# A change to a kernel

A Trainium2 kernel in raw Bass. Each change is traced through the code before it is run; then its result is given, and at the end why.

## The inputs

From the reference program:

~~~python
D_MODEL = 1024
BATCH = 1
SEQ = 512
DEPTH = 1
N_MIXERS = 2
HEAD_DIM = 64
MIX_WIDTH = 3 * D_MODEL // 4
MEM_WIDTH = D_MODEL - MIX_WIDTH
MEM_HEADS = 4
MEM_HEAD_DIM = MEM_WIDTH // MEM_HEADS
MEM_TOKENS = 256
RWKV_HEADS = MIX_WIDTH // HEAD_DIM
DECAY_LORA = 64
ICLR_LORA = 64
GATE_LORA = 128
RWKV_COLS = 3 * MIX_WIDTH + DECAY_LORA + ICLR_LORA + GATE_LORA
RWKV_IN = RWKV_COLS + MEM_WIDTH
DIFF_HEADS = MIX_WIDTH // (2 * HEAD_DIM)
DIFF_IN = 3 * MIX_WIDTH + MEM_WIDTH
D_FF = 4 * D_MODEL
N_RWKV_LAYERS = (DEPTH + N_MIXERS - 1) // N_MIXERS
N_DIFF_LAYERS = DEPTH // N_MIXERS
Q_BLOCK = 128
RMS_EPS = 1e-6
GN_EPS = 64e-5
DEPTH_2 = 2
FOX_HEADS = 8
NSA_HEADS = 8
NSA_KV_GROUPS = 2
NSA_GROUP_SIZE = NSA_HEADS // NSA_KV_GROUPS
CMP_BLOCK = 32
CMP_STRIDE = 16
SLC_BLOCK = 64
N_SELECT = 16
WINDOW = 512
POOL_WINDOWS = (2, 4, 8, 16)
POOL_GROUP = D_MODEL // len(POOL_WINDOWS)
FFN_HIDDEN = -(-8 * D_MODEL // (3 * 256)) * 256
NEG_INF = -1e30
BIG = 1e30
def setup_inputs(seed=0):
    out = dict(first_inputs(seed))
    for name, value in second_inputs(seed + 1).items():
        if name != "x":
            out[name + "_2"] = value
    return out
def setup_inputs(seed=0):
    import zlib
    import numpy as np
    out = dict(_drawn_inputs(seed))
    spreads = {}
    factors = {'mem_norm_g': 8.0,
     'mem_q_norm_g': 8.0,
     'mem_k_norm_g': 8.0,
     'rw_w2': 16.469,
     'rw_a0': 12.544,
     'rw_lnx_b': 44.094,
     'norm_ffn_g': 3.296,
     'rw_k_k': 37.716,
     'rw_k_a': 8.0,
     'rw_lnx_g': 8.0,
     'nsa_cmp_pe_2': 17.749,
     'norm_g_2': 4.953,
     'fox_b_f_2': 4.501,
     'pool_scale_2': 7.909}
    for name, (base, spread) in spreads.items():
        noise = np.random.default_rng([zlib.crc32(name.encode()), seed]).standard_normal(out[name].shape)
        drawn = base * np.exp(spread * noise) if base else spread * noise
        out[name] = jnp.asarray(drawn.astype(out[name].dtype))
    for name, factor in factors.items():
        out[name] = (out[name] * factor).astype(out[name].dtype)
    return out
~~~

## The kernel

This version passes the check below. Parts that the changes do not touch are left out, as marked.

~~~python
from collections import namedtuple
from contextlib import ExitStack
from itertools import product as pairs_of
import concourse.bass as bass
from concourse import mybir
F32 = mybir.dt.float32
F32R = mybir.dt.float32r
ALU = mybir.AluOpType
ACT = mybir.ActivationFunctionType
AX = mybir.AxisListType
P = 128
T = 512
D = 1024
KT = D // P
TT = T // P
M = 256
HD = 64
MIX = 768
PAIRS = MIX // P
LOG_DECAY = 0.6065306597126334
CH = 64
NCH = T // CH
# ... lines 23 to 46 left out
class Kernel:
    def __init__(self, nc, ctx, ins, out):
        self.nc, self.ins, self.out = nc, ins, out
        self.n_blocks, self.given_back = 0, []
        def sb(name, shape):
            return ctx.enter_context(nc.sbuf_tensor(name, shape, F32))
        self.ring = sb("weight_ring", [P, RING, KT * PW])
        self.xT = sb("residual_T", [P, KT, T])
        self.parts_at = -(-nc.sbuf_base // 32) * 32
        self.w_hi = ctx.enter_context(nc.sbuf_tensor("weight_high", [P, RING, KT * PW], F32R))
        self.w_lo = ctx.enter_context(nc.sbuf_tensor("weight_low", [P, RING, KT * PW], F32R))
# ... lines 58 to 64 stand in the diff
        self.pe_T = sb("position_T", [P, 2, 32])
        self.ps = ctx.enter_context(nc.psum_tensor("psum", [P, 8, BANK], F32))
        self.panel_landed = [ctx.enter_context(nc.semaphore(f"panel_landed_{s}")) for s in range(RING)]
        self.panel_high, self.panel_low, self.panel_used = (
            ctx.enter_context(nc.semaphore(f"panel_{s}")) for s in ("high", "low", "used"))
        self.squared, self.counted, self.logged, self.rooted, self.scaled, self.high, self.low = (
            ctx.enter_context(nc.semaphore(f"rows_{s}"))
            for s in ("squared", "counted", "logged", "rooted", "scaled", "high", "low"))
# ... lines 73 to 157 left out
    def split_high(self, act, g0, i, j):
# ... lines 159 to 167 left out
        act.copy(self.w_hi[:, slot, 0:n], self.ring[:, slot, 0:n]).then_inc(self.panel_high, 1)
    def split_low(self, dve, g0, i, j):
# ... lines 170 to 174 left out
        dve.tensor_tensor(self.w_lo[:, slot, 0:n], self.ring[:, slot, 0:n], self.w_hi[:, slot, 0:n],
                          ALU.subtract).then_inc(self.panel_low, 1)
# ... lines 177 to 188 left out
class Phase:
# ... lines 190 to 197 left out
    def sem(self, name):
        self.made.append(self.ctx.enter_context(self.k.nc.semaphore(f"{self.name}_{name}")))
        return self.made[-1]
    def sb(self, name, shape, dtype=F32):
        return self.ctx.enter_context(self.k.nc.sbuf_tensor(f"{self.name}_{name}", shape, dtype))
# ... lines 203 to 216 left out
class Steps:
    def __init__(self, f, name, steps):
        self.sem, self.n, self.at = f.sem(name), len(steps), {s: i for i, s in enumerate(steps)}
# ... lines 220 to 222 left out
    def did(self, name, ins):
        if self.at[name] != self.next % self.n:
            raise ValueError(f"step {name} out of order")
        self.next += 1
        ins.then_inc(self.sem, 1)
    def wait(self, eng, name, rnd, back=0):
        eng.wait_ge(self.sem, self.n * rnd + (self.n * (1 - back) + self.at[name] + 1))
# ... lines 230 to 237 stand in the diff
    both = range(2)
    pe = ["b", "ab", "turn0", "turn1", "k", "x0_1", "x1_1", "turn2", "turn3", "m0_1", "t0_1", "m1_1"]
    for lv in range(2, 6):
# ... lines 241 to 245 left out
    dve = [f"{n}{e}" for n in ("inv_T", "inv_T_eye", "rb", "inv", "aks") for e in both] + ["m0_1", "t0_1", "m1_1"]
# ... lines 247 to 252 left out
class Front:
    def __init__(self, k, f, slab, both, mix, mixed_at):
        self.k, self.f, self.slab, self.both, self.mix = k, f, slab, both, mix
        nc = k.nc
        self.overlay = -(-nc.sbuf_base // 32) * 32
        self.op_hi, self.op_lo = (f.sb(f"operand_{s}", [P, KT, T], F32R) for s in ("high", "low"))
        self.low = f.sb("lora_second", [P, MIX])
        f.sb("spare", [P, 2 * P])
        self.overlay_z = -(-nc.sbuf_base // 32) * 32
        self.z = f.sb("z", [P, 2, T + 1])
# ... lines 263 to 268 stand in the diff
        self.mem_in = both[:, 8:12, :].rearrange("p b t -> p (b t)").rearrange("p (t d) -> p t d", t=2)
        self.x_normed = flat(0, 8).rearrange("p (t d) -> p t d", t=TT)
        self.mem_squares = [flat(8 + 2 * t, 2) for t in range(2)]
        self.q_squares, self.q_rstd = slab[:, 8:10, :], slab[:, 10:12, :]
# ... lines 273 to 275 left out
        self.wide = flat(12, 3)[:, 0:9 * P].rearrange("p (l c) -> p l c", l=9)
        self.vec_a, self.vec_b = slab[0:N_A, 15, 0:P], slab[0:N_B, 15, P:2 * P]
        self.pe_in = slab[0:32, 15, 2 * P:4 * P].rearrange("p (v c) -> p v c", v=2)
        self.lw, self.rate = both[:, 0:PAIRS, :], both[:, PAIRS:2 * PAIRS, :]
        self.q = slab[:, SLAB_Q:SLAB_Q + 2, :]
        self.next_place = self.overlay_z
        self.bh, self.ar, self.ends = f.sb("bh", [P, T]), f.sb("ar", [P, 2, T]), f.sb("ends", [P, NCH - 1])
    def place(self, name, shape):
        at, size = self.next_place, 4
        for n in shape[1:]:
            size *= n
        self.next_place += size
        return self.k.nc.alloc_sbuf_tensor_at(f"scan_{name}", shape, F32, offset=at)
    def banks_free(self, pe, n):
# ... lines 290 to 308 left out
def front(k, t, block, scan):
    nc, ps, ins, f, slab = k.nc, k.ps, k.ins, t.f, t.slab
# ... lines 311 to 315 left out
    heads, scale = 4, HD ** -0.5
    rows_a, rows_rest = vector_rows(k, t)
    groups = [(kind, 2 * i + m) for kind, i in FRONT for m in range(2)]
    moved = [s for s, (kind, b) in enumerate(groups) if kind == "rw" and b < SLAB_Q]
    first_r = groups.index(("rw", 0))
    def sems(*names):
        return [f.sem(n) for n in names]
    x_landed = sems(*(f"x_landed_{i}" for i in range(TT)))
    mem_landed = sems("mem_landed_0", "mem_landed_1")
    rest_landed, low_landed = sems("rest_landed", "low_landed")
    filled, cut, masked, eps_set, zeroed = sems("filled", "cut", "masked", "eps_set", "zeroed")
    x_squared, x_logged, x_rooted, x_scaled, x_turned, x_high, x_low = sems(
        "x_squared", "x_logged", "x_rooted", "x_scaled", "x_turned", "x_high", "x_low")
    gain_landed, gain_turned, gain_copied, rest_turned, rest_copied = sems(
        "gain_landed", "gain_turned", "gain_copied", "rest_turned", "rest_copied")
    mem_squared, mem_logged, mem_rooted, mem_scaled, mem_turned, mem_high, mem_low = sems(
        "mem_squared", "mem_logged", "mem_rooted", "mem_scaled", "mem_turned", "mem_high", "mem_low")
    made, evicted, stepped, shifted = sems("made", "evicted", "stepped", "shifted")
    t.evicted = evicted
    res_turned, res_copied = sems("residual_turned", "residual_copied")
    q_squared, q_summed, q_logged, q_rooted, q_normed = sems("q_squared", "q_summed", "q_logged", "q_rooted", "q_normed")
    k_kept, k_summed, k_logged, k_rooted, k_normed = sems("k_kept", "k_summed", "k_logged", "k_rooted", "k_normed")
    squashed, lora_made, lora_done = sems("squashed", "lora_made", "lora_done")
    scored, topped, negated, exped, inverted, weighed, turned, copied, mixed, placed = sems(
        "scored", "topped", "negated", "exped", "inverted", "weighed", "probs_turned", "probs_copied", "mixed", "placed")
    top, total, inv = (f.sb(s, [P, heads, TT]) for s in ("top", "total", "inverse"))
    scores_at, turn_at, mix_at = ([first_r + n + 2 * h for h in range(heads)] for n in (3, 5, 6))
    half_landed, first_high, first_low = sems("first_panel_half_landed", "first_panel_high", "first_panel_low")
    first_raw, first_hi, first_lo = (w[:, 0, :].rearrange("p (k m) -> p k m", k=KT) for w in (k.ring, k.w_hi, k.w_lo))
    first_parts = ((slice(0, 4), slice(0, P)), (slice(4, KT), slice(0, P)), (slice(0, KT), slice(P, PW)))
    def group_done(eng, s):
        if s % 2:
# ... lines 348 to 351 left out
    def _(sp):
# ... lines 353 to 355 left out
        for n, landed in enumerate((half_landed, k.panel_landed[0])):
# ... lines 357 to 363 left out
        for half, name in enumerate(("rw_w2", "rw_a2")):
# ... lines 365 to 367 left out
    def _(pool):
# ... lines 369 to 374 left out
        def select(n, view, pattern, base, channel, op, fill):
            if n:
                pool.wait_ge(cut, n)
            pool.affine_select(out=view, in_=view, pattern=pattern, compare_op=op, fill=fill, base=base,
                               channel_multiplier=channel).then_inc(cut, 1)
# ... lines 380 to 400 left out
        pool.wait_ge(cut, len(cuts))
# ... lines 402 to 405 left out
        for h in range(heads):
            pool.wait_ge(inverted, h + 1)
            pool.tensor_tensor(t.probs, t.probs, inv[:, h, :].unsqueeze(2).broadcast_to([P, TT, M]), ALU.mult).then_inc(weighed, 1)
# ... lines 409 to 413 left out
    def _(act):
# ... lines 415 to 429 left out
        def first_panel_high(n):
            kts, cols = first_parts[n]
            act.copy(first_hi[:, kts, cols], first_raw[:, kts, cols]).then_inc(first_high if n < 2 else k.panel_high, 1)
# ... lines 433 to 445 left out
        def residual(*kts):
            for kt in kts:
                act.wait_ge(res_turned, kt + 1)
                act.copy(k.xT[:, kt, :], ps[:, 6 + kt % 2, :]).then_inc(res_copied, 1)
# ... lines 450 to 455 left out
        for s, (kind, b) in enumerate(groups):
            bank = ps[:, s % 3, :]
            group_done(act, s)
            if kind == "mem" and b < 2:
                act.copy(k.k_mem[:, b, :], bank[:, 0:M]).then_inc(k_kept, 1)
                act.activation(t.k_squares[:, b, :], bank[:, 0:M], ACT.Square).then_inc(evicted, 1)
            elif kind == "mem":
                act.copy(k.v_mem[:, b - 2, :], bank[:, 0:M]).then_inc(evicted, 1)
            elif b >= SLAB_Q:
                act.copy(slab[:, b, :], bank).then_inc(evicted, 1)
            else:
# ... lines 467 to 471 left out
                act.copy(t.z[:, c % 2, 1:T + 1], bank).then_inc(evicted, 1)
# ... lines 473 to 509 left out
            if s in turn_at:
# ... lines 511 to 514 left out
                act.copy(t.probs_T, ps[:, 6:8, :]).then_inc(copied, 1)
            if s in scores_at:
# ... lines 517 to 520 left out
                for q in range(TT):
                    act.activation(t.probs[:, q, :], ps[:, 4 + q // 2, (q % 2) * M:(q % 2 + 1) * M], ACT.Exp,
                                   bias=top[:, h, q:q + 1], scale=scale, accum_out=total[:, h, q:q + 1]).then_inc(exped, 1)
# ... lines 524 to 532 left out
    def _(dve):
# ... lines 534 to 549 left out
        for kt in range(KT):
            dve.wait_ge(x_high, kt + 1)
            dve.scalar_tensor_tensor(t.op_lo[:, kt, :], ps[:, kt, :], x_gain[:, kt:kt + 1], t.op_hi[:, kt, :],
                                     ALU.mult, ALU.subtract).then_inc(x_low, 1)
# ... lines 554 to 567 left out
        for s, (kind, b) in enumerate(groups):
            if s == 1:
                for kt in range(KT):
                    dve.wait_ge(mem_high, 2 * (kt // 2) + 2)
                    dve.scalar_tensor_tensor(t.mem_lo[:, kt, :], ps[:, 4 + kt // 2, (kt % 2) * M:(kt % 2 + 1) * M],
                                             mem_gain[:, kt:kt + 1], t.mem_hi[:, kt, :], ALU.mult, ALU.subtract).then_inc(mem_low, 1)
# ... lines 574 to 577 left out
            if s in moved:
# ... lines 579 to 581 left out
                if b == 10:
                    dve.wait_ge(turned, heads)
                dve.tensor_tensor(here, z[:, 0:T], z[:, 1:T + 1], ALU.subtract).then_inc(stepped, 1)
# ... lines 585 to 593 left out
            if s in scores_at:
                h = scores_at.index(s)
                dve.wait_ge(scored, h + 1)
                dve.tensor_reduce(top[:, h, :], ps[:, 4:6, :].rearrange("p b (t m) -> p (b t) m", t=2), AX.X, ALU.max)\
                    .then_inc(topped, 1)
                dve.wait_ge(topped, h + 1)
                dve.tensor_scalar(top[:, h, :], top[:, h, :], -scale, None, ALU.mult).then_inc(negated, 1)
            if s - 1 in scores_at:
                h = scores_at.index(s - 1)
                dve.wait_ge(exped, TT * (h + 1))
                dve.reciprocal(inv[:, h, :], total[:, h, :]).then_inc(inverted, 1)
            if s - 1 in mix_at:
                h = mix_at.index(s - 1)
                rows = slice((h % 2) * HD, (h % 2 + 1) * HD)
                dve.wait_ge(mixed, h + 1)
                dve.tensor_copy(slab[rows, SLAB_Q + h // 2, :], ps[rows, 3, :]).then_inc(placed, 1)
            if s == 18:
# ... lines 611 to 616 stand in the diff
            if s == 21:
                scan.unit_key(dve, 0)
                scan.read_key(dve, 0)
            if s == 22:
                scan.against(dve, 0)
            if s == 24:
                scan.bonus(dve, 0)
    @block.tensor
    def _(pe):
        scan.begin_pe(pe)
        pe.wait_ge(cut, 1)
# ... lines 628 to 666 left out
        for s, (kind, b) in enumerate(groups):
# ... lines 668 to 708 left out
            if s == 3:
                residual(2, 3)
                pe.wait_ge(cut, 5)
# ... lines 712 to 743 left out
            if s in mix_at:
# ... lines 745 to 748 left out
                    pe.wait_ge(placed, h)
                for i in range(2):
                    last = pe.matmul(ps[rows, 3, :], k.v_mem[:, i, h * HD:(h + 1) * HD], t.probs_T[:, i, :], start=i == 0, stop=i == 1)
                last.then_inc(mixed, 1)
            if s == 20:
                pe.wait_ge(copied, heads)
                scan.key_norm(pe, 0)
# ... lines 756 to 762 stand in the diff
    sq, rn, kk, kn, cum, mid, v_st, e_pos = (mix[:, i, :] for i in range(8))
    prev = slab[:, SLAB_WA, :]
    rk_sum, kh = sq, kn
    bh, ar, ends = t.bh, t.ar, t.ends
    ah, rh = ar[:, 0, :], ar[:, 1, :]
# ... lines 768 to 774 left out
    ab, inv, x = (two(s, [TT, CH]) for s in ("ab", "inv", "x"))
    at_state = at_ab + 4 * 4 * T
    at_temps = at_state + 4 * (NCH - 1) * PAIRS * HD
    temps = [nc.alloc_sbuf_tensor_at(f"close_{s}", [P, 2, T], F32, offset=at_temps + 4 * 2 * T * n) for n, s in enumerate(("rstd", "squares"))]
    state = nc.alloc_sbuf_tensor_at("close_state", [P, NCH - 1, PAIRS, HD], F32, offset=at_state)
# ... lines 780 to 782 left out
    act_s, dve_s, pool_s, pe_s = (Steps(f, n, s) for n, s in zip(
        ("act_done", "vector_done", "pool_done", "tensor_done"), main_steps()))
    act_p, dve_p, pool_p, pe_p = (Steps(f, n, s) for n, s in zip(
        ("act_prepared", "vector_prepared", "pool_prepared", "tensor_prepared"),
        (PREP_ACT, PREP_DVE, PREP_POOL, PREP_PE)))
# ... lines 788 to 803 left out
    def out_halves(first, half):
        return ps[:, first:first + 2, half * TT * CH:(half + 1) * TT * CH].rearrange("p c (q k) -> p c q k", q=TT)
    OUT_Q, OUT_G, OUT_Y, OUT_H = (0, 0), (0, 1), (3, 0), (3, 1)
    mids = per_chunk(cum)[:, :, CH // 2 - 1:CH // 2]
# ... lines 808 to 813 stand in the diff
        act_p.did("v_still", act.copy(v_st[:], blk(slab, SLAB_V + p)))
    def root(act, p):
        dve_p.wait(act, "kk_clip", p)
        act_p.did("kk_log", act.activation(rn, rn, ACT.Ln, scale=KK_SCALE))
        act_p.wait(act, "kk_log", p)
        act_p.did("kk_root", act.activation(rn, rn, ACT.Exp, scale=-0.5, bias=k.eps[:, 2:3]))
    def decays(act, p):
        pool_p.wait(act, "mid", p)
        dve_p.wait(act, "rh_kept", p, 1)
        act_p.did("e_pos", act.activation(e_pos, mid, ACT.Exp, scale=-LOG_DECAY))
        pool_p.wait(act, "mid_prev", p)
        act_p.wait(act, "e_pos", p)
        act_p.did("e_neg", act.activation(mid, mid, ACT.Exp, scale=LOG_DECAY))
        act_p.did("e_prev", act.activation(prev, prev, ACT.Exp, scale=-LOG_DECAY))
        pool_p.wait(act, "passes", p)
        act_p.did("pass", act.activation(blk(passes, p), ends[:], ACT.Exp, scale=-LOG_DECAY))
    def clip(dve, p):
        pe_p.wait(dve, "kk_sum", p)
        dve_p.wait(dve, "kk", p, 1)
        dve_p.did("kk_clip", dve.tensor_scalar(rn, ps[:, 7, :], 1e-24, None, ALU.max))
# ... lines 834 to 839 stand in the diff
        dve_p.wait(dve, "rk", p, 1)
        dve_p.did("k_part", dve.scalar_tensor_tensor(kn, blk(rate, p), 1.0, blk(slab, SLAB_K + p), ALU.subtract, ALU.mult))
        dve_p.wait(dve, "k_part", p)
        dve_p.did("k_new", dve.scalar_tensor_tensor(kn, kn, col(cols["rw_k_a"], p), blk(slab, SLAB_K + p), ALU.mult, ALU.add))
    def unit_key(dve, p):
        act_p.wait(dve, "kk_root", p)
        pool_p.wait(dve, "b", p, 1)
        dve_p.wait(dve, "ah", p, 1)
        dve_p.did("kk", dve.scalar_tensor_tensor(kk, blk(slab, SLAB_K + p), col(cols["rw_k_k"], p), rn, ALU.mult, ALU.mult))
    def read_key(dve, p):
        pe_p.wait(dve, "kk_sum", p)
        dve_p.wait(dve, "k_new", p)
        dve_p.did("rk", dve.scalar_tensor_tensor(rk_sum[:], blk(slab, SLAB_R + p), col(cols["rw_r_k"], p), kn, ALU.mult, ALU.mult))
    def against(dve, p):
        act_p.wait(dve, "e_prev", p)
        dve_p.wait(dve, "kk", p)
        pe_s.wait(dve, "turn3", p, 1)
        dve_p.did("ah", dve.scalar_tensor_tensor(ah, kk, -1.0, prev, ALU.mult, ALU.mult))
    def bonus(dve, p):
        pe_p.wait(dve, "rk_sum", p)
        act_p.wait(dve, "v_still", p)
        dve_p.did("bonus", dve.tensor_tensor(blk(slab, SLAB_V + p), ps[:, 7, :], v_st[:], ALU.mult))
        pool_p.wait(dve, "rh", p)
        dve_p.wait(dve, "rk", p)
        dve_p.did("rh_kept", dve.tensor_tensor(blk(slab, SLAB_R + p), blk(slab, SLAB_R + p), e_pos, ALU.mult))
    def middles(pool, p):
        dve_p.wait(pool, "cum", p)
        pool_p.wait(pool, "bh", p, 1)
        pool_p.wait(pool, "kh", p, 1)
        pool_p.did("mid", pool.tensor_tensor(per_chunk(mid), per_chunk(cum), mids.broadcast_to([P, NCH, CH]), ALU.subtract))
        pool_p.wait(pool, "mid", p)
        dve_p.wait(pool, "ah", p, 1)
        pool_p.did("mid_prev", pool.tensor_tensor(prev, mid, blk(lw, p), ALU.subtract))
        act_p.wait(pool, "pass", p, 1)
        pool_p.did("ends", pool.tensor_tensor(ends[:].unsqueeze(2), per_chunk(cum)[:, 0:NCH - 1, CH - 1:CH], mids[:, 0:NCH - 1], ALU.subtract))
        pool_p.wait(pool, "ends", p)
        pool_p.did("passes", pool.tensor_tensor(ends[:].unsqueeze(2), ends[:].unsqueeze(2), mids[:, 1:NCH], ALU.add))
    def scaled_keys(pool, p):
        dve_p.wait(pool, "kk", p)
        pe_s.wait(pool, "turn3", p, 1)
        pool_p.did("b", pool.tensor_tensor(bh[:], kk, blk(rate, p), ALU.mult))
        act_p.wait(pool, "e_neg", p)
        pool_p.wait(pool, "b", p)
        pool_p.did("bh", pool.tensor_tensor(bh[:], bh[:], mid, ALU.mult))
        dve_p.wait(pool, "rk", p)
        pool_p.did("kh", pool.tensor_tensor(kh[:], kn, mid, ALU.mult))
    def reader(pool, p):
# ... lines 887 to 895 stand in the diff
        pe_p.did("rk_sum", pe.matmul(ps[:, 7, :], k.head_ones[:], rk_sum[:], start=True, stop=True))
    def begin_act(act):
        act_s.begin(act)
        act_p.begin(act)
    def begin_dve(dve):
        dve_s.begin(dve)
        dve_p.begin(dve)
    def begin_pool(pool):
        pool_s.begin(pool)
        pool_p.begin(pool)
    def begin_pe(pe):
        pe_s.begin(pe)
        pe_p.begin(pe)
    def main(block, close):
        @block.scalar
        def _(act):
            def main(p, prep_next):
                def keep_tok(q):
                    pe_s.wait(act, f"turn{q}", p)
                    act_s.did(f"tok{q}", act.copy(tok[:, q, 0:4, :], ps[:, 6 + q % 2, :].rearrange("p (n t) -> p n t", n=4)))
                def keep_x(e, lv):
                    pe_s.wait(act, f"x{e}_{lv}", p)
# ... lines 918 to 920 left out
                for e in range(2):
                    pe_s.wait(act, "ab", p)
# ... lines 923 to 932 left out
                act_s.wait(act, "tok3", p)
# ... lines 934 to 939 left out
                pe_s.wait(act, "av", p)
# ... lines 941 to 950 left out
                for e in range(2):
                    pe_s.wait(act, f"wu{e}", p)
                    act_s.did(f"wu{e}", act.copy(w_u[e][:], ps[:, bank_t[e], :].rearrange("p (q c) -> p q c", q=TT)))
                pe_s.wait(act, "out", p)
# ... lines 955 to 961 left out
        def _(dve):
            def main(p, prep_next):
                def add_m(e, lv):
                    pe_s.wait(dve, f"m{e}_{lv}", p)
                    dve_s.wait(dve, f"m{e}_{lv - 1}" if lv > 1 else f"inv_T_eye{e}", p)
                    dve_s.did(f"m{e}_{lv}", dve.tensor_tensor(inv_T[e][:], low(bank_m[e]), inv_T[e][:], ALU.add))
                def add_t(e, lv):
                    pe_s.wait(dve, f"t{e}_{lv}", p)
                    dve_s.did(f"t{e}_{lv}", dve.tensor_tensor(inv[e][:], low(bank_t[e]), inv[e][:], ALU.add))
                for e in range(2):
                    pe_s.wait(dve, "b", p)
# ... lines 973 to 978 left out
                for e in range(2):
                    act_s.wait(dve, f"ab{e}", p)
                    dve_s.did(f"inv{e}", dve.tensor_tensor(inv[e][:], ab[e][:], mask(0), ALU.mult))
                for e in range(2):
                    pe_s.wait(dve, "k", p)
                    dve_s.did(f"aks{e}", dve.tensor_tensor(aks[e][:], twos(bank_m[e]), k.tri[:, MASK_BEFORE_T:MASK_UPTO_T + 1, :].unsqueeze(1)
# ... lines 985 to 990 stand in the diff
                for lv in range(2, 6):
                    add_t(1, lv - 1)
                    add_m(0, lv)
# ... lines 994 to 996 left out
                    if prep_next and lv == 2:
                        new_key(dve, p + 1)
                    if prep_next and lv == 3:
                        clip(dve, p + 1)
                    if prep_next and lv == 4:
                        unit_key(dve, p + 1)
                    if not prep_next and lv == 3:
                        k.split_low(dve, 0, 0, len(FRONT) + 1)
                if prep_next:
                    read_key(dve, p + 1)
                    against(dve, p + 1)
                    bonus(dve, p + 1)
                pe_s.wait(dve, "out", p)
                eye = k.eye64[:].unsqueeze(1).unsqueeze(1).broadcast_to([P, 2, TT, HD])
                dve_s.did("g", dve.tensor_tensor(by_parity(blk(lw, p)), out_halves(*OUT_G), eye, ALU.add))
                dve_p.wait(dve, "rh_kept", p)
# ... lines 1013 to 1023 left out
        def _(pool):
            def main(p, prep_next, fold_last=True):
                def cut(e, lv):
                    act_s.wait(pool, f"ab{e}", p)
# ... lines 1028 to 1030 left out
                for e in range(2):
                    dve_s.wait(pool, f"inv{e}", p)
# ... lines 1033 to 1052 left out
        def _(pe):
# ... lines 1054 to 1058 left out
            def main(p, prep_next):
# ... lines 1060 to 1073 left out
                def make_m(e, lv):
                    act_s.wait(pe, f"x{e}_{lv}", p)
# ... lines 1076 to 1094 left out
                dve_p.wait(pe, "ah", p)
                pool_p.wait(pe, "rh", p)
                act_s.wait(pe, "wu1", p, 1)
# ... lines 1098 to 1103 left out
                act_s.wait(pe, "y", p, 1)
# ... lines 1105 to 1109 left out
                act_p.wait(pe, "v_still", p)
                dve_p.wait(pe, "bonus", p)
                act_s.wait(pe, "av", p, 1)
# ... lines 1113 to 1120 left out
                act_s.wait(pe, "ab1", p)
                make_x(0, 1)
                make_x(1, 1)
                act_s.wait(pe, "tok0", p)
                turn(2)
                act_s.wait(pe, "tok1", p)
# ... lines 1127 to 1131 left out
                for lv in range(2, 6):
# ... lines 1133 to 1139 left out
                    if lv == 2:
                        act_s.wait(pe, "tok3", p)
# ... lines 1142 to 1149 left out
                for e in range(2):
                    act_s.wait(pe, "av", p)
# ... lines 1152 to 1156 left out
                if prep_next:
                    bonus_sum(pe, p + 1)
                act_s.wait(pe, "wu0", p)
                act_s.wait(pe, "wu1", p)
# ... lines 1161 to 1174 left out
                pe_s.did("out", last)
            for p in range(PAIRS):
                main(p, p + 1 < PAIRS)
            close.pe(pe)
# ... lines 1179 to 1185 stand in the diff
    def __init__(self, k, f, slab, lw, rate, passes, out, state, temps, ar, scan, mix):
        self.k, self.slab, self.lw, self.rate, self.passes, self.out, self.scan, self.mix = k, slab, lw, rate, passes, out, scan, mix
        self.state = state
        self.rstd, self.squares = temps
# ... lines 1190 to 1203 left out
    def load(self, sp):
        self.scan.pe_s.wait(sp, "turn3", PAIRS - 1)
        sp.dma_start(self.g2, self.k.ins["rw_g2"][0]).then_inc(self.landed, 16)
        self.k.load_panels(sp, self.k.first_panel["w_out"] + 4)
    def tables(self, pool):
        self.scan.pe_s.wait(pool, "turn3", PAIRS - 1)
        pool.tensor_scalar(self.mean_of, self.k.head_ones[:], 1.0 / HD, None, ALU.mult).then_inc(self.meant, 1)
        pool.wait_ge(self.meant, 1)
        pool.tensor_tensor(self.centre_of, self.k.ident[:], self.mean_of, ALU.subtract).then_inc(self.meant, 1)
# ... lines 1213 to 1219 left out
    def keep_gate(self, act, i):
        act.wait_ge(self.gate_made, i + 1)
        act.copy(self.out[:, self.order[i], :], self.k.ps[:, 7 - i, :]).then_inc(self.gate_kept, 1)
    def keep_memory(self, act):
        self.scan.dve_p.wait(act, "rh_kept", PAIRS - 1)
        act.copy(self.out[:, PAIRS:KT, :], self.slab[:, SLAB_Q:SLAB_Q + 2, :])
        self.k.split_high(act, 0, 0, len(FRONT) + 1)
    def pe(self, pe):
        ps, slab, lw, state = self.k.ps, self.slab, self.lw, self.state
# ... lines 1229 to 1247 left out
        self.scan.act_s.wait(pe, "av", PAIRS - 1)
        for i in range(2):
            self.gate(pe, i)
        self.scan.act_s.wait(pe, "y", PAIRS - 1)
# ... lines 1252 to 1311 left out
    def root(self, act, p):
# ... lines 1313 to 1319 left out
    def dve(self, dve):
        ps, slab, rate, state = self.k.ps, self.slab, self.rate, self.state
# ... lines 1322 to 1340 left out
        self.scan.act_s.wait(dve, "y", PAIRS - 1)
# ... lines 1342 to 1368 left out
class MixOperand:
# ... lines 1370 to 1373 left out
        self.hi, self.lo = (k.nc.alloc_sbuf_tensor_at(f"mix_{name}", [P, KT, T], F32R, offset=at + size * n) for n, name in enumerate(("high", "low")))
        self.high, self.low = f.sem("mix_high"), f.sem("mix_low")
    def high_of(self, act, b):
        act.copy(self.hi[:, b, :], self.mix[:, b, :]).then_inc(self.high, 1)
    def low_of(self, dve, b):
        dve.wait_ge(self.high, self.order.index(b) + 1)
        dve.tensor_tensor(self.lo[:, b, :], self.mix[:, b, :], self.hi[:, b, :], ALU.subtract).then_inc(self.low, 1)
# ... lines 1381 to 1384 left out
def rwkv_block(k, mix, mixed_at, mix_parts):
    with Phase(k, "rwkv") as g:
# ... lines 1387 to 1389 left out
        with Phase(k, "front") as f:
            t = Front(k, f, slab, both, mix, mixed_at)
            scan = scan_chunks(k, t, passes, mix)
# ... lines 1393 to 1395 left out
FOX_H, NSA_H, GROUPS = 8, 8, 2
# ... lines 1397 to 1428 left out
class Banks:
    def __init__(self, f):
        self.f, self.pairs, self.owners = f, 0, [[], [], []]
    def sems(self, name, *parts):
        return [self.f.sem(f"{name}_{s}") for s in parts]
# ... lines 1434 to 1449 left out
class Stream:
    def __init__(self, k, t, g0, kinds, sums, name="stream", bank_set=lambda pos: 3 * (pos % 2)):
# ... lines 1452 to 1463 left out
        self.summed, self.high, self.low, self.done, self.halved, self.kept, self.read = t.sems(
# ... lines 1465 to 1491 left out
    def sum_quarters(self, eng, pos):
# ... lines 1493 to 1500 left out
        eng.tensor_tensor(s2, s1, raw[:, 0, 0], ALU.subtract).then_inc(self.summed, 1)
        eng.tensor_tensor(raw[:, 0, 1], raw[:, 0, 0], raw[:, 0, 1], ALU.subtract).then_inc(self.summed, 1)
        eng.wait_ge(self.summed, 4 * n + 2)
        eng.tensor_tensor(s4, raw[:, 1, 0], s2, ALU.subtract).then_inc(self.summed, 1)
# ... lines 1505 to 1529 left out
        for source, high, low in self.parts(u):
# ... lines 1531 to 1540 left out
        for source, high, low in self.parts(u):
# ... lines 1542 to 1622 left out
    def keep(self, act, pos, n, to):
# ... lines 1624 to 1627 left out
        act.copy(to, self.bank(pos, 2 if n == 1 else 0)).then_inc(self.kept, 1)
# ... lines 1629 to 1641 left out
class Turner:
    def __init__(self, t, name, tiles, aside, fine=()):
        self.tiles, self.aside = tiles, aside
        self.turned, self.high, self.low = t.sems(name, "turned", "high", "low")
# ... lines 1646 to 1655 left out
    def turn(self, pool, q, first_ready, b22_ready, b21_ready):
        r = self.tile(q)
        pool.wait_ge(*first_ready)
        pool.tensor_tensor(r[:, 4], r[:, 0], r[:, 1], ALU.subtract).then_inc(self.turned, 1)
        pool.wait_ge(*b22_ready)
        pool.wait_ge(self.turned, 4 * q + 1)
        pool.tensor_tensor(r[:, 5], r[:, 3], r[:, 4], ALU.subtract).then_inc(self.turned, 1)
        pool.tensor_tensor(r[:, 6], r[:, 3], r[:, 0], ALU.subtract).then_inc(self.turned, 1)
        pool.wait_ge(*b21_ready)
        pool.wait_ge(self.turned, 4 * q + 2)
        pool.tensor_tensor(r[:, 7], r[:, 2], r[:, 5], ALU.subtract).then_inc(self.turned, 1)
    def split_high(self, act, q, n, to, *ready):
        lo, hi = self.groups(q)[n]
        for wait in ready:
# ... lines 1670 to 1672 left out
        if lo == 0:
            act.copy(self.aside[:, 0, q, :], self.tile(q)[:, 0, :])
            lo = 1
        act.copy(to[:, lo - 1:hi - 1, :], self.tile(q)[:, lo:hi, :]).then_inc(self.high, 1)
    def split_low(self, dve, q, n, to, to_high):
# ... lines 1678 to 1682 left out
        dve.tensor_tensor(to[:, lo - 1:hi - 1, :], self.tile(q)[:, lo:hi, :], to_high[:, lo - 1:hi - 1, :],
                          ALU.subtract).then_inc(self.low, 1)
# ... lines 1685 to 1722 left out
        self.total, at = place("square_total", [P, T], F32, -(-at // 32) * 32)
# ... lines 1724 to 1726 left out
class NormSums:
    def __init__(self, t, name, squares, total):
        self.t, self.two, self.total = t, squares, total
        self.squared, self.added, self.counted, self.logged, self.rooted = t.sems(name, "squared", "added", "counted", "logged", "rooted")
# ... lines 1731 to 1736 left out
    def add_of(self, dve, b):
# ... lines 1738 to 1742 left out
        dve.tensor_tensor(self.total[:], self.total[:], self.squares(b), ALU.add).then_inc(self.added, 1)
    def count(self, pe):
        pe.wait_ge(self.added, KT - 1)
        pe.matmul(self.t.k.ps[:, 7, :], self.t.k.ones[:], self.total[:], start=True, stop=True).then_inc(self.counted, 1)
class NormOperand(NormSums):
    def __init__(self, t, name, gain, squares, total):
        super().__init__(t, name, squares, total)
        self.gain = gain
        self.high, self.low = t.sems(f"{name}_operand", "high", "low")
# ... lines 1752 to 1757 left out
    def low_of(self, dve, b):
        dve.wait_ge(self.high, b + 1)
        dve.scalar_tensor_tensor(self.t.op_lo[:, b, :], self.t.k.xT[:, b, :], self.gain[:, b:b + 1], self.t.op_hi[:, b, :],
                                 ALU.mult, ALU.subtract).then_inc(self.low, 1)
class FirstOutput:
    def __init__(self, k, t, mix, sums, gain, stream, turner):
        self.k, self.t, self.mix, self.sums, self.gain, self.stream, self.turner = k, t, mix, sums, gain, stream, turner
        self.g0 = k.first_panel["w_out"]
        self.made, self.taken, self.gained = t.sems("w_out", "made", "taken", "gained")
# ... lines 1767 to 1870 left out
class FeedForward:
    def __init__(self, k, t, sums, first, stream, turner, next_x):
        self.k, self.t, self.sums, self.first, self.stream, self.turner, self.next_x = k, t, sums, first, stream, turner, next_x
        self.bent, self.bent_second, self.high, self.low, self.made, self.freed, self.added = t.sems(
            "ffn", "bent", "bent_second", "high", "low", "made", "freed", "added")
        self.last = len(FFN) - 1
        self.after = stream.g0 + len(FFN)
        self.bent_aside, = t.sems("ffn", "bent_aside")
# ... lines 1879 to 1944 left out
    def bend_opening(self, act, pos):
        self.stream.ended(act, pos)
        self.wait_quad(act, pos)
        for m, sem in enumerate((self.bent, self.bent_aside)):
# ... lines 1949 to 1955 left out
    def hidden_high(self, act, pos):
# ... lines 1957 to 1961 left out
        act.copy(self.blocks(self.t.hidden_hi, p).rearrange("p b t -> p (b t)"), self.quad(pos).rearrange("p n t -> p (n t)")).then_inc(self.high, 1)
# ... lines 1963 to 2019 left out
    def hidden_low(self, dve, pos):
        p = FFN[pos][1]
        dve.wait_ge(self.high, p + 1)
        dve.tensor_tensor(self.blocks(self.t.hidden_lo, p).rearrange("p b t -> p (b t)"), self.quad(pos).rearrange("p n t -> p (n t)"),
                          self.blocks(self.t.hidden_hi, p).rearrange("p b t -> p (b t)"), ALU.subtract).then_inc(self.low, 1)
# ... lines 2025 to 2107 left out
def attn_project(k, t, block, a, x, mid_done, ahead):
    ps, ins, g0, heads, f = k.ps, k.ins, k.first_panel["attn_in"], t.mix, t.f
# ... lines 2110 to 2116 left out
    landed, w_landed, made, by_dve, by_act, filled, cut, token_logged, token_rooted = t.sems(
        "attn_in", "landed", "w_landed", "made", "by_dve", "by_act", "filled", "cut", "token_logged", "token_rooted")
    opened, biased, softened, gated, turned, kept_gates, negated, forgot, summed, steep_zero, steep_high, steep_low = t.sems(
        "attn_in", "opened", "biased", "softened", "gated", "gates_turned", "gates_kept", "negated", "forgot", "summed", "steep_zero", "steep_high",
        "steep_low")
    blank, blocked, mapped, bent, compressed, high, low, picked = t.sems(
# ... lines 2123 to 2174 left out
    def _(pool):
# ... lines 2176 to 2186 left out
        for n, base in enumerate((0, -32)):
            if n:
                pool.wait_ge(cut, n)
            pool.affine_select(out=a.pick32[:], in_=a.pick32[:], pattern=[[-1, FOX_H]], compare_op=ALU.not_equal, fill=-1.0,
                               base=base, channel_multiplier=1).then_inc(cut, 1)
        pool.wait_ge(cut, 2)
        pool.affine_select(out=a.cmp_dist[:], in_=a.cmp_dist[:], pattern=[[P, TT], [-16, 32]], compare_op=ALU.is_ge,
                           fill=BIG, base=-31, channel_multiplier=1).then_inc(cut, 1)
# ... lines 2195 to 2269 left out
    def _(act):
# ... lines 2271 to 2280 left out
        for s, (n, m) in enumerate(groups):
# ... lines 2282 to 2299 left out
            if s in parted:
                act.wait_ge(by_dve, done_by_dve)
                for rows, to in parts_of(s)[0]:
                    act.copy(to, raw_of(s)[rows]).then_inc(high, 1)
# ... lines 2304 to 2320 left out
            if s == first_of[5] + 1:
                act.wait_ge(turned, 1)
                act.wait_ge(compressed, 1)
                act.copy(a.gates[:], ps[:, 6, 2 * P:2 * P + TT * 32].rearrange("p (t c) -> p t c", t=TT)[:, :, 8:32]).then_inc(kept_gates, 1)
                act.copy(a.kc[:], ps[:, 6:8, 0:32]).then_inc(kept_gates, 1)
                for r in range(0, P, 32):
                    act.copy(a.vc[r:r + 32], ps[0:32, 6:8, HD:2 * HD]).then_inc(kept_gates, 1)
# ... lines 2328 to 2342 left out
    def _(dve):
        k.split_low(dve, g0, 0, 2)
        dve.wait_ge(x.rooted, 1)
        dve.wait_ge(cut, 2)
        dve.tensor_copy(a.pick[:], a.pick32[:]).then_inc(picked, 1)
        dve.tensor_scalar(a.steep[:], k.rstd[:], 0.0, None, ALU.mult).then_inc(steep_zero, 1)
        for s, (n, m) in enumerate(groups):
# ... lines 2350 to 2367 left out
            if s == first_values + 1:
                dve.wait_ge(cut, 3)
# ... lines 2370 to 2373 left out
            if s in parted:
# ... lines 2375 to 2377 left out
                for rows, hi, to in parts_of(s)[1]:
                    dve.tensor_tensor(to, raw_of(s)[rows], hi, ALU.subtract).then_inc(low, 1)
# ... lines 2380 to 2387 left out
            if s == first_of[3]:
# ... lines 2389 to 2399 left out
                dve.tensor_tensor(a.steep[32:32 + FOX_H], soft, a.steep[0:FOX_H], ALU.subtract).then_inc(steep_low, 1)
                dve.memset(hidden, 0.0).then_inc(blank, 1)
    return freed(n_panels - 1)
class Compressed:
    heads = NSA_H // GROUPS
    def __init__(self, k, a, room, f):
        self.k, self.a, self.room = k, a, room
        self.lowest, self.total, self.weight = a.cmp_lowest, a.cmp_total, a.cmp_weight
# ... lines 2408 to 2421 left out
    def copy(self, act, g):
        act.wait_ge(self.scored, g + 1)
        act.copy(self.z(g), self.bank(g)).then_inc(self.copied, 1)
# ... lines 2425 to 2447 left out
    def weigh(self, dve, g):
        total, weight = self.total[:, g], self.weight[:, g]
# ... lines 2450 to 2478 left out
        self.heads = heads
        size = KT * T * 4
        self.hi, self.lo = (k.nc.alloc_sbuf_tensor_at(f"heads_{name}", [P, KT, T], F32R, offset=at + size * n) for n, name in enumerate(("high", "low")))
        self.high, self.low = f.sem("heads_high"), f.sem("heads_low")
# ... lines 2483 to 2493 left out
        self.k, self.a, self.heads, self.out = k, a, heads, out
# ... lines 2495 to 2512 left out
        self.top, self.total, self.weight = (f.sb(s, [P, self.slots, TT]) for s in ("top", "total", "weight"))
# ... lines 2514 to 2622 left out
        bank, to = self.k.ps[:, self.turn_bank + n % 2, :], self.w_T[:, s % 2]
# ... lines 2624 to 2631 left out
        (eng.copy if i in self.by_act else eng.tensor_copy)(to, bank).then_inc(self.copied(n)[0], 1)
# ... lines 2633 to 2785 left out
class Tail(Banks):
    def __init__(self, k, f, base, heads):
        self.heads = heads
# ... lines 2789 to 2791 left out
        def place(name, shape, dtype, offset=None):
# ... lines 2793 to 2796 left out
            if offset is None:
                offset, end = end, end + size
# ... lines 2799 to 2808 left out
        self.total, _ = place("square_total", [P, T], F32)
        self.post, _ = place("post_rstd", [P, T], F32)
        self.floor = self.post
        self.inv, _ = place("inverse_counts", [P, P], F32)
# ... lines 2813 to 2821 left out
        self.before, _ = place("band_before", [P, 4, 16], F32, at_sums + 4 * 8 * P)
# ... lines 2823 to 2834 left out
class Project:
    def __init__(self, k, t, name, kts, x, gain, after):
        self.k, self.t, self.name, self.x, self.gain, self.after = k, t, name, x, gain, after
# ... lines 2838 to 2860 left out
        k, ps, n, x = self.k, self.k.ps, self.n, self.x
# ... lines 2862 to 2943 left out
    def root(self, act, h):
# ... lines 2945 to 3001 left out
    def __init__(self, k, t, name, before, gain=None):
        self.k, self.t, self.before, self.gain = k, t, before, gain
        self.parted, self.taken, self.high, self.low = t.sems(f"{name}_intake", "parted", "taken", "high", "low")
# ... lines 3005 to 3022 left out
        high, low = t.operand(b, h)
# ... lines 3024 to 3067 left out
        self.gained, self.turned, self.high, self.low = t.sems(name, "gained", "turned", "high", "low")
# ... lines 3069 to 3092 left out
class Gated:
# ... lines 3094 to 3102 left out
        self.scaled, self.bent, self.joined, self.high, self.low, self.opened, self.gathered = t.sems(
            name, "scaled", "bent", "joined", "high", "low", "opened", "gathered")
# ... lines 3105 to 3379 left out
    def root(self, act, h):
# ... lines 3381 to 3552 left out
        x.before = before
# ... lines 3554 to 3566 left out
class PoolMixer:
    def __init__(self, k, t, before, gain, post_gain):
        self.k, self.t, self.before, self.gain, self.post_gain = k, t, before, gain, post_gain
        self.scale = k.col_b[:, ROW_B["pool_scale_2"]:ROW_B["pool_scale_2"] + KT]
        self.x = Intake(k, t, "pool", before)
        self.landed, self.filled, self.cut, self.inverted, self.weighed, self.built = t.sems(
            "pool", "landed", "filled", "cut", "inverted", "weighed", "built")
# ... lines 3574 to 3587 left out
    def tables(self, block):
        k, t = self.k, self.t
        @block.gpsimd
        def _(pool):
            filled, cut = self.filled, self.cut
# ... lines 3593 to 3598 left out
    def bands(self, block):
        k, t = self.k, self.t
        @block.gpsimd
        def _(pool):
            filled, cut, weighed, built = self.filled, self.cut, self.weighed, self.built
# ... lines 3604 to 3642 left out
    def root(self, act, h):
# ... lines 3644 to 3660 left out
        k, t, ps = self.k, self.t, self.k.ps
# ... lines 3662 to 3691 left out
    def sum_pairs(self, dve, h, squares, squared, summed):
        pairs = squares.rearrange("p q (o h) t -> p q o h t", h=2)[:, :, :, h, :]
        total = pairs[:, 0]
# ... lines 3695 to 3702 left out
        t, ps = self.t, self.k.ps
# ... lines 3704 to 3721 left out
        k, t, ps = self.k, self.t, self.k.ps
# ... lines 3723 to 3758 left out
    def emit(self, block):
        k, t, x, before = self.k, self.t, self.x, self.before
# ... lines 3761 to 3767 left out
        def _(act):
            def square(h, b):
# ... lines 3770 to 3800 left out
    ps = k.ps
# ... lines 3802 to 3894 left out
def kernel(**inputs):
# ... lines 3896 to 3900 left out
    for name, value in inputs.items():
# ... lines 3902 to 3904 left out
        ins[name] = nc.dram_tensor(f"in_{name}", arrays[f"in_{name}"].shape, F32, kind="ExternalInput").ap()
# ... lines 3906 to 3909 left out
~~~

## The check

Each version is built for the chip and then run in the instruction-level simulator with its race detector on. The run must end, and the outputs must be finite and agree with the reference within bounds. A version can fail by a data race, a semaphore race, a deadlock, NaN or inf, wrong values, a read of memory that it has not written, or a refusal by the build. The simulator fills memory that was never written with NaN and refuses most reads of bytes that still belong to an earlier tile.

## Change 1, to the kernel above

~~~diff
--- before.py
+++ after.py
@@ -58,7 +58,9 @@
         self.rstd = sb("rstd", [P, T])
         self.ident = sb("identity", [P, P])
         self.ones = sb("ones", [P, P])
+        head_ones_at = -(-nc.sbuf_base // 32) * 32
         self.head_ones = sb("head_ones", [P, P])
+        self.head_ones_r = nc.alloc_sbuf_tensor_at("head_ones_rounded", [P, P], F32R, offset=head_ones_at)
         self.eps = sb("eps_columns", [P, 4])
         self.col_a = sb("columns_a", [P, N_A])
         self.col_b = sb("columns_b", [P, N_B])
@@ -230,8 +232,8 @@
 SLAB_R, SLAB_K, SLAB_V, SLAB_WA, SLAB_G, SLAB_Q = 0, 6, 12, 18, 19, 20
 LEVELS = range(1, 6)
 MASK_LEVEL0_T, MASK_BEFORE_T, MASK_UPTO_T = 6, 7, 8
-PREP_ACT = ["k_squared", "v_still", "kk_log", "kk_root", "e_pos", "e_neg", "e_prev", "pass"]
-PREP_DVE = ["cum", "k_part", "k_new", "kk_clip", "kk", "rk", "ah", "bonus", "rh_kept"]
+PREP_ACT = ["k_squared", "k_high", "v_still", "kk_log", "kk_root", "e_pos", "e_neg", "e_prev", "pass"]
+PREP_DVE = ["cum", "k_low", "k_part", "k_new", "kk_clip", "kk", "rk", "ah", "bonus", "rh_kept"]
 PREP_POOL = ["mid", "mid_prev", "ends", "passes", "b", "bh", "kh", "rh"]
 PREP_PE = ["kk_sum", "rk_sum"]
 def main_steps():
@@ -263,6 +265,8 @@
         self.sums = f.sb("square_sums", [P, TT + 2])
         self.mem_hi = nc.alloc_sbuf_tensor_at("front_mem_high", [P, KT, M], F32R, offset=mixed_at)
         self.mem_lo = nc.alloc_sbuf_tensor_at("front_mem_low", [P, KT, M], F32R, offset=mixed_at + 4 * KT * M)
+        self.key_lo, self.key_hi = (nc.alloc_sbuf_tensor_at(f"scan_key_{n}", [P, T], F32R, offset=mixed_at + 4 * T * i)
+                                    for i, n in enumerate(("low", "high")))
         def flat(first, n):
             return slab[:, first:first + n, :].rearrange("p b t -> p (b t)")
         self.x_in = both[:, 0:8, :].rearrange("p b t -> p (b t)").rearrange("p (t d) -> p t d", t=TT)
@@ -611,6 +615,7 @@
                 dve.wait_ge(lora_done, 2 * PAIRS)
                 scan.decay_sum(dve, 0)
             if s == 19:
+                scan.key_low(dve, 0)
                 scan.new_key(dve, 0)
             if s == 20:
                 scan.clip(dve, 0)
@@ -756,7 +761,7 @@
             if s == 23:
                 scan.bonus_sum(pe, 0)
         pe.wait_ge(placed, heads)
-Scan = namedtuple("Scan", "square still root decays clip decay_sum new_key unit_key read_key against bonus middles scaled_keys reader key_norm bonus_sum begin_act begin_dve begin_pool begin_pe main act_s dve_p pe_s state temps")
+Scan = namedtuple("Scan", "square still root decays clip decay_sum key_low new_key unit_key read_key against bonus middles scaled_keys reader key_norm bonus_sum begin_act begin_dve begin_pool begin_pe main act_s dve_p pe_s state temps")
 def scan_chunks(k, t, passes, mix):
     nc, ps, f, slab, lw, rate = k.nc, k.ps, t.f, t.slab, t.lw, t.rate
     cols = {n: k.col_a[:, ROW_A[n]:ROW_A[n] + PAIRS] for n in ("rw_k_k", "rw_k_a", "rw_r_k")}
@@ -808,6 +813,8 @@
     def square(act, p):
         pe_p.wait(act, "rk_sum", p, 1)
         act_p.did("k_squared", act.activation(sq, blk(slab, SLAB_K + p), ACT.Square, scale=col(cols["rw_k_k"], p)))
+        act_p.wait(act, "k_squared", p)
+        act_p.did("k_high", act.copy(t.key_hi[:], sq))
     def still(act, p):
         pe_s.wait(act, "turn3", p, 1)
         dve_p.wait(act, "bonus", p, 1)
@@ -834,6 +841,9 @@
     def decay_sum(dve, p):
         pool_p.wait(dve, "passes", p, 1)
         dve_p.did("cum", dve.tensor_tensor_scan(cum, k.restart[:], blk(lw, p), 0.0, ALU.mult, ALU.add))
+    def key_low(dve, p):
+        act_p.wait(dve, "k_high", p)
+        dve_p.did("k_low", dve.tensor_tensor(t.key_lo[:], sq, t.key_hi[:], ALU.subtract))
     def new_key(dve, p):
         pe_s.wait(dve, "turn3", p, 1)
         pool_p.wait(dve, "kh", p, 1)
@@ -887,9 +897,10 @@
         act_p.wait(pool, "e_pos", p)
         pool_p.did("rh", pool.tensor_tensor(rh, blk(slab, SLAB_R + p), e_pos, ALU.mult))
     def key_norm(pe, p):
-        act_p.wait(pe, "k_squared", p)
+        dve_p.wait(pe, "k_low", p)
         dve_p.wait(pe, "bonus", p, 1)
-        pe_p.did("kk_sum", pe.matmul(ps[:, 7, :], k.head_ones[:], sq, start=True, stop=True))
+        pe.matmul(ps[:, 7, :], k.head_ones_r[:], t.key_hi[:], start=True, stop=False)
+        pe_p.did("kk_sum", pe.matmul(ps[:, 7, :], k.head_ones_r[:], t.key_lo[:], start=False, stop=True))
     def bonus_sum(pe, p):
         dve_p.wait(pe, "kk_clip", p)
         dve_p.wait(pe, "rk", p)
@@ -985,6 +996,7 @@
                                                            .broadcast_to([P, TT, 2, CH]), ALU.mult))
                 if prep_next:
                     decay_sum(dve, p + 1)
+                    key_low(dve, p + 1)
                 add_m(0, 1)
                 add_t(0, 1)
                 add_m(1, 1)
@@ -1179,7 +1191,7 @@
         @block.sync
         def _(sp):
             close.load(sp)
-    return Scan(square, still, root, decays, clip, decay_sum, new_key, unit_key, read_key, against, bonus, middles, scaled_keys, reader, key_norm, bonus_sum,
+    return Scan(square, still, root, decays, clip, decay_sum, key_low, new_key, unit_key, read_key, against, bonus, middles, scaled_keys, reader, key_norm, bonus_sum,
                 begin_act, begin_dve, begin_pool, begin_pe, main, act_s, dve_p, pe_s, state, temps)
 class Close:
     order = (4, 5, 0, 1, 2, 3)
~~~

### Trace

1. The diff, in order.
 - Kernel: `head_ones_r`, an F32R name for a [128,128] range at the 32-aligned base taken just before `head_ones`.
 - Step lists: `k_high` in PREP_ACT (8 to 9), `k_low` in PREP_DVE (9 to 10).
 - Front: `key_lo` at `mixed_at`, `key_hi` at `mixed_at + 2048`, each [128,512] F32R, 2048 bytes per partition.
 - Front DVE loop: `key_low(dve, 0)` at s == 19, before `new_key`.
 - Scan tuple and return: field `key_low` added.
 - `square`: an ACT copy of `sq` into `key_hi`.
 - `key_low`: DVE subtract into `key_lo`.
 - `key_norm`: one fp32 matmul becomes two F32R matmuls into bank 7, with the `k_squared` wait replaced by `k_low`.
 - DVE main: `key_low(p + 1)` after `decay_sum`.

2. Is `head_ones_r` on the bytes of `head_ones`? The offset expression rounds `sbuf_base` up to 32, and the next allocation is `head_ones`. `parts_at` uses the same form before `weight_high`. 128·4 = 512 bytes are covered exactly. The writer of `head_ones` works under the F32 name on left-out lines. The old `key_norm` read the same bytes at the same point on the same queue, and `bonus_sum` still does, so the new read is no earlier. The value 1.0 needs no rounding. Whether the builder demands an F32R-typed producer for a matmul operand is not shown, and the Trainium skill does not say.

3. Where do the key tiles lie? `mem_hi` takes 4·8·256 = 8192 bytes at `mixed_at`, `mem_lo` the next 8192, in all 16384, the size of a [8,512] fp32 buffer. `sq, rn, ...` are `mix[:, 0, :]`, `mix[:, 1, :]`. If `mixed_at` is the address of `mix`, which the paired arguments indicate but whose line is left out, `key_lo` is exactly `sq` and `key_hi` exactly `rn`. The order ("low", "high") fits that.

4. Does the in-place subtraction damage anything? `key_low` reads `sq[i]` and writes the same address. The engine skill page limits fp32 `tensor_tensor` to 1x, so no second port runs ahead over the other half. ACT's copy must have finished with `sq`: `act_p.wait(dve, "k_high", p)` demands it. No later line wants the old squares: the next use is `rk_sum`, written by `read_key` after `pe_p.wait(dve, "kk_sum", p)`. Closed by that wait.

5. Does `key_hi` trample a live `rn`? Round p writes it in `square`, after `pe_p.wait(act, "rk_sum", p, 1)`. For p = 1 this means `rk_sum` of pair 0, whose matmul waited for DVE `rk` of pair 0. In PREP_DVE `kk`, the last reader of `rn`, comes before `rk`, so the DVE count includes it. ACT's `root` is earlier on ACT, and `kk` waited for `kk_root`. The same chain covers p = 5. In the other direction `clip` writes `rn` only after `kk_sum`, which is on the second matmul; the TensorE page states that matmuls complete in program order, so the first has read `key_hi` too.

6. Pair 0: `key_hi` lands on `mem_hi` blocks 2 and 3. The old `sq` write at that time already landed on blocks 0 and 1, and the memory matmuls read all eight blocks; ACT's `group_done` for those groups comes before `square(act, 0)` in the loop. Another holder of mix block 1 before the old `clip` at s == 20 is not visible in the printed lines.

7. Counts. ACT waits use n = 9. In `square(act, 0)` the own wait is 9 + 0 + 1 = 10 and `k_high` is number 11, taking the back=1 form's implied offset of n from `begin`. The DVE wait for `k_high` in round 0 is 9 + 1 + 1 = 11. For p = 5 it is 45 + 9 + 2 = 56. `k_low` in round 0 is 10 + 1 + 1 = 12, and in round 5 it is 62. All values derive from the lists, and each semaphore is incremented by one engine. The `did` order holds: `k_squared`, `k_high`, then `v_still`; on DVE `cum` (s 18), `k_low`, `k_part`, `k_new` (s 19), `kk_clip` (s 20). In main it is `decay_sum`, `key_low`, `new_key` at lv 2, `clip` at lv 3. The out-of-order error does not arise.

8. Does the `k_squared` wait dropped from PE leave a gap? `k_low` waits for `k_high`, and ACT issued that after waiting on `k_squared`, so both operands are ordered before the matmuls. Bank 7 keeps `dve_p.wait(pe, "bonus", p, 1)`. ACT and DVE do not write bank 7 here. The pair `start=True, stop=False` then `start=False, stop=True` has no other matmul between, so the zero region of bank 7 stays with this group.

9. Values: high is the rounded square and low the remainder written as F32R, as `split_high` and `split_low` do for weights. Times ones, the sum is close to the fp32 one. Shapes: 128x128 by 128x512, one bank. `copy` and `tensor_tensor` with F32R output are used for the weights as well.

10. Can DVE hang at s == 19? It now needs ACT's `square(0)`. PE already needed that at s == 20. ACT's z evictions up to s 20 use `c % 2`, so on the evidence of two buffers they want DVE steps of about two groups earlier, which precede `key_low`. `new_key` at s == 19 reads the K block already. The exact ACT position is left out, though no cycle appears.

11. Can DVE hang in main? `key_low(p + 1)` stands before `add_m(0, 1)`. Its producer needs only `rk_sum(p)`, from the previous preparation. If ACT issued `square(p + 1)` behind a `keep_x` of level 2, that copy would need PE work depending on the DVE level-1 additions, and a cycle would form. The call sits in left-out ACT lines. The printed lines do not establish such a place, and level-1 `keep_x` and the `tok` copies rest on masks and turns, whose DVE work is issued before this point. Unresolved, with no cycle shown.

12. Weighing. Byte hazards close through `rk_sum` back 1, `k_high`, `k_low` and `kk_sum`. The riskiest new access is the ACT write of `key_hi` over `rn`, closed by `pe_p.wait(act, "rk_sum", p, 1)`. Remaining doubts are the hidden place of `square(p + 1)` against the earlier DVE wait, and the build's treatment of `head_ones_r`. The forecast is a pass.

Verdict before the run: it passes the check (chance of passing: 76 in 100).

### Result

The version read memory that it had not written, or went out of bounds.

~~~text
RuntimeError: Attempt to read data for sbuf tensor head_ones_rounded_49 (id: 14) accessed memory that's potentially conflicting with
  - head_ones (line 52, 
~~~

## Trying a fix

The message refuses a read through `head_ones_rounded` because its bytes may conflict with `head_ones`; it is cut after `line 52,`. Change 1 allocates `head_ones_r` at `head_ones_at`, over the 512 bytes per partition of `head_ones`, and adds no instruction that writes it. The first matmul in `key_norm` therefore reads bytes whose last writer used the older name. Trace step 2 proved the addresses equal, but equal bytes do not give the new name a write. The key tiles differ: `square` writes `key_hi` and `key_low` writes `key_lo` before the matmuls. A repair needs an F32R write in storage where fp32 `head_ones` survives for `bonus_sum` and `tables`. The block of `kk` likely lies at `mixed_at + 8 * T`; it is idle from `b` and `ah` until `unit_key`, so no extra space is needed. DVE can refill it each round.

~~~diff
--- before.py
+++ after.py
@@ -59,7 +59,5 @@
         self.ident = sb("identity", [P, P])
         self.ones = sb("ones", [P, P])
-        head_ones_at = -(-nc.sbuf_base // 32) * 32
         self.head_ones = sb("head_ones", [P, P])
-        self.head_ones_r = nc.alloc_sbuf_tensor_at("head_ones_rounded", [P, P], F32R, offset=head_ones_at)
         self.eps = sb("eps_columns", [P, 4])
         self.col_a = sb("columns_a", [P, N_A])
@@ -234,5 +232,5 @@
 MASK_LEVEL0_T, MASK_BEFORE_T, MASK_UPTO_T = 6, 7, 8
 PREP_ACT = ["k_squared", "k_high", "v_still", "kk_log", "kk_root", "e_pos", "e_neg", "e_prev", "pass"]
-PREP_DVE = ["cum", "k_low", "k_part", "k_new", "kk_clip", "kk", "rk", "ah", "bonus", "rh_kept"]
+PREP_DVE = ["cum", "k_ones", "k_low", "k_part", "k_new", "kk_clip", "kk", "rk", "ah", "bonus", "rh_kept"]
 PREP_POOL = ["mid", "mid_prev", "ends", "passes", "b", "bh", "kh", "rh"]
 PREP_PE = ["kk_sum", "rk_sum"]
@@ -268,4 +266,5 @@
         self.key_lo, self.key_hi = (nc.alloc_sbuf_tensor_at(f"scan_key_{n}", [P, T], F32R, offset=mixed_at + 4 * T * i)
                                     for i, n in enumerate(("low", "high")))
+        self.head_ones_r = nc.alloc_sbuf_tensor_at("head_ones_rounded", [P, P], F32R, offset=mixed_at + 4 * T * 2)
         def flat(first, n):
             return slab[:, first:first + n, :].rearrange("p b t -> p (b t)")
@@ -843,4 +842,7 @@
         dve_p.did("cum", dve.tensor_tensor_scan(cum, k.restart[:], blk(lw, p), 0.0, ALU.mult, ALU.add))
     def key_low(dve, p):
+        pool_p.wait(dve, "b", p, 1)
+        dve_p.wait(dve, "ah", p, 1)
+        dve_p.did("k_ones", dve.tensor_copy(t.head_ones_r[:], k.head_ones[:]))
         act_p.wait(dve, "k_high", p)
         dve_p.did("k_low", dve.tensor_tensor(t.key_lo[:], sq, t.key_hi[:], ALU.subtract))
@@ -900,6 +902,6 @@
         dve_p.wait(pe, "k_low", p)
         dve_p.wait(pe, "bonus", p, 1)
-        pe.matmul(ps[:, 7, :], k.head_ones_r[:], t.key_hi[:], start=True, stop=False)
-        pe_p.did("kk_sum", pe.matmul(ps[:, 7, :], k.head_ones_r[:], t.key_lo[:], start=False, stop=True))
+        pe.matmul(ps[:, 7, :], t.head_ones_r[:], t.key_hi[:], start=True, stop=False)
+        pe_p.did("kk_sum", pe.matmul(ps[:, 7, :], t.head_ones_r[:], t.key_lo[:], start=False, stop=True))
     def bonus_sum(pe, p):
         dve_p.wait(pe, "kk_clip", p)
~~~

Every read of `head_ones_r` now follows a counted write under that name, ordered for PE by `k_low`. The waits on `b` and `ah` protect the previous `kk`; the chain `kk_sum`, `kk_clip`, `kk_root` holds back the next. `PREP_DVE` grows to 11 and its waits derive from the list. The remaining risks are the left-out meaning of `mixed_at`, a hidden user of that block in the front, and the key aliases or the place of `square`, which the first fault may have hidden. Chance of passing: 77 in 100.

The patched version passed the check.

The run confirms that an F32R tile with its own counted write passes the check; the patched version was not run on a chip. The patch cures the fault and keeps the split sum. It costs one DVE copy per pair, because `kk` overwrites the tile. The wait on `b` repeats order that `bonus` gave, since DVE waits there for `rh`, which follows `b` in `PREP_POOL`. `bonus` does not give the order on `ah`: its own DVE wait is for `rk`, which comes before `ah` in `PREP_DVE`. Placing the tile over `kk` was a guess at `mixed_at`, marked likely, because the line that sets `mixed_at` is left out. A separate F32R tile in `Front` could be filled once, space permitting.

## Why change 1 failed

The rule comes from the check's text and the refusal: most reads must go through the tensor that owns the bytes, and a tensor comes to own them by a write under its name. Before the change the sum of squares was made by one fp32 matmul that read `k.head_ones[:]`, the name under which those bytes had been filled. `bonus_sum` still reads them so.

On a chip the alias would likely do no harm (not run). An operand is a start address and steps, as the Trainium skill's SBUF page says. The bytes were already written for the old fp32 `key_norm`, and `bonus_sum` still reads them. On that evidence only the checker objects.

The trace in hindsight. Step 2 went wrong. It recorded that "The writer of `head_ones` works under the F32 name" and then closed on timing: "so the new read is no earlier". That assumes readiness of the bytes is enough, while the stated check also "refuses most reads of bytes that still belong to an earlier tile". Step 2 moved the doubt to whether the builder wants an F32R producer, and step 12 repeated it as a build matter, so the ownership refusal was never tested.

Step 9 holds, and its precedent already showed the difference: `split_high` writes `self.w_hi` and `split_low` writes `self.w_lo` under their own F32R names, while nothing writes `head_ones_r`. The same contrast stood beside it in `key_hi` and `key_lo`, overlays that the patched version keeps. The semaphore values of step 7 (10, 11, 56, 12, 62) recount correctly for the failing version; the patched version lengthens `PREP_DVE` to 11 and so moves the DVE ones. The open point of step 11 was not this failure: the patched version leaves the place of `square` as it was and ran to the end.

To carry over. When a change adds a second tensor name over allocated bytes, for another dtype or for any other reason, look for a write under that new name before its first read; for most reads, correct bytes written in time under the old name do not satisfy this simulator.
